# A change to a kernel

A Trainium2 kernel in Tile. Each change is traced through the code before it is run; then its result is given, and at the end why.

## The inputs

From the reference program:

~~~python
D_MODEL = 1024
BATCH = 1
SEQ = 1024
DEPTH = 1
EPS = 1e-6
N_BRANCH = 3
BRANCH_WIDTH = D_MODEL // 2
GLA_HEADS = 4
GLA_DV = BRANCH_WIDTH // GLA_HEADS
GLA_DK = GLA_DV // 2
GLA_RANK = 16
GLA_TAU = 16.0
GLA_CHUNK = 16
GLA_QK = GLA_HEADS * GLA_DK
GLA_V = GLA_HEADS * GLA_DV
SC_WIDTH = BRANCH_WIDTH
CONV_K = 3
DIL_PATTERNS = ((128, 1), (512, 4), (2048, 16))
DIL_GROUPS = len(DIL_PATTERNS)
DIL_HEADS = 4
DIL_HD = BRANCH_WIDTH // DIL_HEADS
DIL_W = DIL_GROUPS * DIL_HEADS * DIL_HD
DIL_BLOCK = 128
ROPE_THETA = 10000.0
D_FF = 2816
IN_SIZES = (GLA_QK, GLA_QK, GLA_V, GLA_V, GLA_RANK,
            SC_WIDTH, SC_WIDTH, SC_WIDTH,
            DIL_W, DIL_W, DIL_W)
IN_COLS = sum(IN_SIZES)
kernel_name = "hybrid_gated_gla_shortconv_dilated_attn"
_drawn_inputs = setup_inputs
def setup_inputs(seed: int = 0) -> dict:
    key = jax.random.key(seed)
    ks = jax.random.split(key, 24)
    f32 = jnp.float32
    def nrm(k, shape, scale):
        return jax.random.normal(k, shape, f32) * scale
    def gain(k, shape):
        return 1.0 + 0.02 * jax.random.normal(k, shape, f32)
    x = jax.random.normal(ks[0], (BATCH, SEQ, D_MODEL), f32)
    offset = jax.random.randint(ks[1], (BATCH, 1), 0, 4096, dtype=jnp.int32)
    positions = (offset + jnp.arange(SEQ, dtype=jnp.int32)[None, :]).astype(jnp.int32)
    return {
        "x": x,
        "positions": positions,
        "w_in": nrm(ks[2], (DEPTH, D_MODEL, IN_COLS), D_MODEL ** -0.5),
        "w_alpha_up": nrm(ks[3], (DEPTH, GLA_RANK, GLA_QK), GLA_RANK ** -0.5),
        "b_alpha": nrm(ks[4], (DEPTH, GLA_QK), 0.1),
        "gla_norm_g": gain(ks[5], (DEPTH, GLA_DV)),
        "sc_conv_w": nrm(ks[6], (DEPTH, CONV_K, SC_WIDTH), CONV_K ** -0.5),
        "w_gate": nrm(ks[7], (DEPTH, D_MODEL, N_BRANCH * D_MODEL), D_MODEL ** -0.5),
        "b_gate": nrm(ks[8], (DEPTH, N_BRANCH * D_MODEL), 0.02),
        "w_branch": nrm(ks[9], (DEPTH, N_BRANCH, BRANCH_WIDTH, D_MODEL), BRANCH_WIDTH ** -0.5),
        "w_mix_out": nrm(ks[10], (DEPTH, D_MODEL, D_MODEL), D_MODEL ** -0.5),
        "pre_mix_g": gain(ks[11], (DEPTH, D_MODEL)),
        "post_mix_g": gain(ks[12], (DEPTH, D_MODEL)),
        "pre_ffn_g": gain(ks[13], (DEPTH, D_MODEL)),
        "post_ffn_g": gain(ks[14], (DEPTH, D_MODEL)),
        "w_ff_gate": nrm(ks[15], (DEPTH, D_MODEL, D_FF), D_MODEL ** -0.5),
        "w_ff_up": nrm(ks[16], (DEPTH, D_MODEL, D_FF), D_MODEL ** -0.5),
        "ff_conv_w": nrm(ks[17], (DEPTH, CONV_K, D_FF), CONV_K ** -0.5),
        "ff_conv_b": nrm(ks[18], (DEPTH, D_FF), 0.02),
        "w_ff_down": nrm(ks[19], (DEPTH, D_FF, D_MODEL), D_FF ** -0.5),
    }
def setup_inputs(seed=0):
    import zlib
    import numpy as np
    out = dict(_drawn_inputs(seed))
    spreads = {}
    factors = {'b_alpha': 3.052,
     'gla_norm_g': 5.73,
     'b_gate': 8.0,
     'post_mix_g': 3.507,
     'pre_ffn_g': 3.299,
     'post_ffn_g': 4.964,
     'ff_conv_b': 4.892}
    for name, (base, spread) in spreads.items():
        noise = np.random.default_rng([zlib.crc32(name.encode()), seed]).standard_normal(out[name].shape)
        drawn = base * np.exp(spread * noise) if base else spread * noise
        out[name] = __import__('jax').numpy.asarray(drawn.astype(out[name].dtype))
    for name, factor in factors.items():
        out[name] = (out[name] * factor).astype(out[name].dtype)
    return out
~~~

## The kernel

This version passes the check below. Parts that the changes do not touch are left out, as marked.

~~~python
import math
from contextlib import ExitStack, nullcontext
import numpy as np
import concourse.bass as bass
from concourse import mybir
from concourse._compat import with_exitstack
F32 = mybir.dt.float32
F32R = mybir.dt.float32r
I32 = mybir.dt.int32
U8 = mybir.dt.uint8
AF = mybir.ActivationFunctionType
OP = mybir.AluOpType
T = 1024
D = 1024
FF = 2816
EPS = 1e-6
HD = 128
SCALE = HD ** -0.5
THETA = 10000.0
IN_COLS = 7696
COL_GQ, COL_GK, COL_GV, COL_GO, COL_A = 0, 256, 512, 1024, 1536
COL_SB, COL_SC, COL_SX = 1552, 2064, 2576
COL_DQ, COL_DK, COL_DV = 3088, 4624, 6160
NEG = -1.0e30
K_ID, K_MA, K_M2, K_INV = 0, 128, 384, 512
K_ALL = 513
M_ID, M_LV = 0, 128
M_ALL = 128 + 7 * 64
C_BG, C_SW, C_FW, C_FB, C_BA = 0, 24, 36, 102, 124
C_ALL = 126
# ... lines 31 to 48 left out
def two_pi_parts():
    parts, rest = [], 2.0 * math.pi
    for _ in range(5):
        e = math.floor(math.log2(rest))
        q = 2.0 ** (e - 5)
        v = math.floor(rest / q) * q
        parts.append(v)
        rest -= v
    parts.append(rest)
    return parts
@with_exitstack
def trunk(ctx: ExitStack, tc, x, positions, w_in, w_alpha_up, b_alpha, gla_norm_g, sc_conv_w,
# ... lines 61 to 63 left out
    V, S, G, PE = nc.vector, nc.scalar, nc.gpsimd, nc.tensor
    main = ctx.enter_context(tc.tile_pool(name="main", bufs=1))
    rawp = ctx.enter_context(tc.tile_pool(name="raw", bufs=3))
    wp = ctx.enter_context(tc.tile_pool(name="wp", bufs=2))
    sm = ctx.enter_context(tc.tile_pool(name="sm", bufs=2))
    psum = ctx.enter_context(tc.tile_pool(name="psum", bufs=1, space=bass.MemoryType.PSUM))
    dram = ctx.enter_context(tc.tile_pool(name="dram", bufs=1, space=bass.MemoryType.DRAM))
    def pt(tag, name):
        return psum.tile([128, 512], F32, name=name, tag=tag,
                         bufs={"g": 4, "s": 2, "t": 1, "o": 1}[tag])
    def slot(tag, shape, dt=F32, name=None):
        return main.tile(shape, dt, name=name or tag, tag=tag)
    d_sig = dram.tile([3 * D, T], F32, name="d_sig")
    d_ysc = dram.tile([512, T], F32, name="d_ysc")
    d_qk = dram.tile([2, 1536, T], F32, name="d_qk")
    d_gqk = dram.tile([512, T], F32, name="d_gqk")
    d_go = dram.tile([8, 128, 512], F32, name="d_go")
    d_v = dram.tile([3, T, 512], F32, name="d_v")
    d_x1 = dram.tile([T, D], F32, name="d_x1")
    d_act = dram.tile([FF, T], F32, name="d_act")
    d_st = [dram.tile([48, 128], F32, name=f"d_st{i}") for i in range(4)]
    d_c = [dram.tile([3, T], F32, name=f"d_c{i}") for i in range(4)]
    cst = main.tile([128, K_ALL], F32, name="cst")
# ... lines 87 to 90 left out
    mk = main.tile([128, M_ALL], U8, name="mk")
    identm = mk[:, :128]
    def row_bcast(dst, src, n, off=0):
        nc.sync.dma_start(dst, bass.AP(tensor=src.tensor, offset=src.offset + off, ap=[[0, 128], [1, n]]))
# ... lines 95 to 98 left out
    w_br2 = w_branch.rearrange("l b r c -> (l b r) c")
    w_mix2 = w_mix_out.rearrange("l r c -> (l r) c")
# ... lines 101 to 103 left out
    eps = main.tile([128, 1], F32, name="eps")
    V.memset(eps, EPS)
    S.activation(sm.tile([128, 1], F32, name="rq"), eps, AF.Sqrt)
    def rstd(ss, n, w=1):
        if w == 2:
            s1 = sm.tile([128, 1], F32, name="rs")
            V.tensor_tensor(s1, ss[:, :1], ss[:, 1:], op=OP.add)
            ss, w = s1, 1
        q = sm.tile([128, w], F32, name="rq")
        S.activation(q, ss, AF.Sqrt, bias=eps, scale=1.0 / n)
        v = sm.tile([128, w], F32, name="rv")
        V.tensor_scalar(v, ss, 1.0 / n, EPS, op0=OP.mult, op1=OP.add)
        r0 = sm.tile([128, w], F32, name="rr")
        V.reciprocal(r0, q)
        t = sm.tile([128, w], F32, name="rt")
# ... lines 119 to 124 left out
        r = sm.tile([128, w], F32, name="ro")
        V.tensor_tensor(r, r0, t, op=OP.mult)
        return r
    def split(h, l, src, eng=V):
        S.activation(h, src, AF.Copy)
        eng.tensor_tensor(l, src, h.bitcast(F32), op=OP.subtract)
    class W:
        pass
    def wload(aps, shape):
        raws = []
        for ap in aps:
            raws.append(rawp.tile([128, shape[0] // len(aps), shape[1]], F32, name="raw", tag="raw"))
            nc.sync.dma_start(raws[-1], ap)
        return raws
    def wunit(aps, shape, pool=None, raws=None, eng=V):
        u = W()
        a, n = shape
        if pool is None:
            u.h = wp.tile([128, a, n], F32R, name="wh", tag="wh")
            u.l = wp.tile([128, a, n], F32R, name="wl", tag="wl")
        else:
            u.h, u.l = pool
        step = a // len(aps)
        for i, ap in enumerate(aps):
            raw = raws[i] if raws else wload([ap], [step, n])[0]
            split(u.h[:, i * step:(i + 1) * step], u.l[:, i * step:(i + 1) * step], raw, eng)
        return u
    def cols_of(src, c0, n=256, k=8):
        v = src.rearrange("(k p) c -> p k c", p=128)
        h = k // 2
        return [v[:, :h, c0:c0 + n], v[:, h:k, c0:c0 + n]], [k, n]
    def wcols(src, c0, n=256, k=8):
        return wunit(*cols_of(src, c0, n, k))
    def gemm_row(ps, u, c0, kw, kx, xs, st, en):
        a, b = u.h[:, kw, c0:c0 + 128], u.l[:, kw, c0:c0 + 128]
        for h in range(2):
            PE.matmul(ps[h], a, xs[h][0][:, kx, :], start=st, stop=False)
        for h in range(2):
            PE.matmul(ps[h], a, xs[h][1][:, kx, :], start=False, stop=False)
        for h in range(2):
            PE.matmul(ps[h], b, xs[h][0][:, kx, :], start=False, stop=en)
    def gemm(wl_, c0, ks, xs, name):
        ps = [pt("g", f"{name}{h}") for h in range(2)]
        wh, wl = wl_
        nk = len(ks)
        for i, (kw, kx) in enumerate(ks):
            st, en = i == 0, i == nk - 1
            a = wh[:, kw, c0:c0 + 128]
            b = wl[:, kw, c0:c0 + 128]
            for h in range(2):
                PE.matmul(ps[h], a, xs[h][0][:, kx, :], start=st, stop=False)
            for h in range(2):
                PE.matmul(ps[h], a, xs[h][1][:, kx, :], start=False, stop=False)
            for h in range(2):
                PE.matmul(ps[h], b, xs[h][0][:, kx, :], start=False, stop=en)
        return ps
# ... lines 181 to 213 left out
    def seven(src, c0, B, Ts, tmp, dst, use):
# ... lines 215 to 219 left out
        for i in range(2):
            sets.append([wp.tile([128, 4, 4, 128], F32R, name=n, tag=n) for n in ("wh", "wl")])
# ... lines 222 to 224 left out
        G.tensor_tensor(s1, A21, A22, op=OP.add)
        split(*op(2), s1)
        G.tensor_tensor(s2, s1, A11, op=OP.subtract)
        split(*op(3), s2)
        G.tensor_tensor(s1, A12, s2, op=OP.subtract)
        split(*op(4), s1)
        G.tensor_tensor(A21, A11, A21, op=OP.subtract)
# ... lines 232 to 235 left out
        def prod(ps, a, b, first):
            for k in range(4):
                for n, (x, y) in enumerate(((0, 0), (0, 1), (1, 0))):
                    PE.matmul(ps, a[x][:, k], b[y][:, k], start=first and k == 0 and n == 0,
                              stop=k == 3 and n == 2, skip_group_check=not first)
        X, Y, Z = pt("g", "sX"), pt("s", "sY"), pt("g", "sZ")
# ... lines 242 to 246 left out
        V.tensor_tensor(c11, c11, Y, op=OP.add)
# ... lines 248 to 255 left out
        V.tensor_tensor(c12, c12, Z, op=OP.add)
        prod(X, op(5), tt(2), False)
        V.tensor_tensor(c22, c22, X, op=OP.add)
        use(0, 1, c12)
        use(1, 1, c22)
        def rest():
            prod(X, op(6), tt(3), False)
            use(1, 0, X)
        pending.append(rest)
    pending = []
    def last_product():
        while pending:
            pending.pop(0)()
    class Ring:
        def __init__(self, aps):
            self.aps, self.n = aps, 0
        def __call__(self, *_):
            self.n += 1
            return self.aps[(self.n - 1) % len(self.aps)]
    def halves_ring(tags=("t0", "t1", "t2")):
        ts = [slot(t, [128, 2, 512], name="ring") for t in tags]
        return Ring([t[:, i] for t in ts for i in range(2)])
    H = [[main.tile([128, 8, 512], F32R, name=f"H{h}{c}", tag=f"H{h}{c}") for c in "hl"] for h in range(2)]
    def to_channels(src, t, dst):
        hh, hl = dst[t // 4]
        c0 = (t % 4) * 128
        for q in range(2):
            p = pt("s", "tr")
            for k in range(4):
                PE.transpose(p[:, k * 128:(k + 1) * 128], src[:, (q * 4 + k) * 128:(q * 4 + k + 1) * 128], ident)
            pv = p.rearrange("p (k t) -> p k t", k=4)
            split(hh[:, q * 4:q * 4 + 4, c0:c0 + 128], hl[:, q * 4:q * 4 + 4, c0:c0 + 128], pv)
# ... lines 288 to 302 left out
    for t in range(8):
        xt = xg[t // 4][:, t % 4]
        ss = sm.tile([128, 1], F32, name="ss")
# ... lines 306 to 308 left out
        V.scalar_tensor_tensor(xt2, xt, r, gpre, op0=OP.mult, op1=OP.mult)
# ... lines 310 to 322 left out
    cols = main.tile([128, C_ALL], F32, name="cols")
# ... lines 324 to 326 left out
    ggl = main.tile([128, 128], F32, name="ggl")
    row_bcast(ggl, gla_norm_g, 128)
    wup = main.tile([32, 256], F32, name="wup")
# ... lines 330 to 333 left out
    TS = [slot(f"G{i}", [128, 2, 4, 512], F32R, name=f"T{i}") for i in range(4)]
    STMP = [fr[:, 3, :512], fr[:, 3, 512:]]
    def gate_out(dt):
        def use(i, l, c, to=None):
            d = dt + i
            o = to if to is not None else (ring() if (i, l) == (1, 0) else c)
            S.activation(o, c, AF.Sigmoid, bias=cols[:, C_BG + d:C_BG + d + 1])
            nc.sync.dma_start(d_sig[d * 128:(d + 1) * 128, l * 512:l * 512 + 512], o)
        return use
# ... lines 343 to 347 left out
        hs = lambda l: slice(l * 512, l * 512 + 512)
        def use_c(i, l, c):
            if (i, l) == (1, 0):
                S.activation(cx[1][:, hs(0)], c, AF.Copy)
        def use_x(i, l, c, jp=jp):
            V.tensor_tensor(cx[i][:, hs(l)], cx[i][:, hs(l)], c, op=OP.mult)
            if (i, l) in ((0, 1), (1, 0)):
                j = 2 * jp + i
                w = [cols[:, C_SW + 4 * a + j:C_SW + 4 * a + j + 1] for a in range(3)]
                S.activation(y[i], cx[i], AF.Copy, scale=w[2])
                V.scalar_tensor_tensor(y[i][:, 1:], cx[i][:, :T - 1], w[1], y[i][:, 1:], op0=OP.mult, op1=OP.add)
                V.scalar_tensor_tensor(y[i][:, 2:], cx[i][:, :T - 2], w[0], y[i][:, 2:], op0=OP.mult, op1=OP.add)
        def use_b(i, l, c, jp=jp):
            V.tensor_tensor(y[i][:, hs(l)], y[i][:, hs(l)], c, op=OP.mult)
            r = (2 * jp + i) * 128
            nc.sync.dma_start(d_ysc[r:r + 128, hs(l)], y[i][:, hs(l)])
# ... lines 364 to 368 left out
    pos = rawp.tile([128, T], I32, name="pos", tag="raw")
# ... lines 370 to 372 left out
    MAGIC = 1.5 * 2.0 ** 23
# ... lines 374 to 377 left out
    PI = 3.14159265
    V.tensor_scalar(nn, ang, PI, -2.0 * math.pi, op0=OP.is_gt, op1=OP.mult)
    V.tensor_tensor(ang, ang, nn, op=OP.add)
    V.tensor_scalar(nn, ang, -PI, 2.0 * math.pi, op0=OP.is_lt, op1=OP.mult)
    V.tensor_tensor(ang, ang, nn, op=OP.add)
# ... lines 383 to 391 left out
    DIL = (1, 4, 16)
    SW = Ring([fr[:, 2, :512], fr[:, 2, 512:]])
# ... lines 394 to 412 left out
    def gla_out(w):
        def use(i, l, c):
            o = ring() if (i, l) == (1, 0) else c
            if w == 0 or o is not c:
                S.activation(o, c, AF.Copy, scale=0.125 if w == 0 else 1.0)
            r = (2 * w + i) * 128
            nc.sync.dma_start(d_gqk[r:r + 128, l * 512:l * 512 + 512], o)
        return use
    seven(w_in2, COL_GQ, H, TS, STMP, ring, gla_out(0))
    seven(w_in2, COL_GK, H, TS, STMP, ring, gla_out(1))
    vops = Ring([wp.tile([128, 2, 4, 256], F32R, name=n, tag=n) for n in ("wh", "wl", "wh", "wl")])
    vsrc = [fr[:, i].rearrange("p (k c) -> p k c", k=4) for i in range(4)]
    vsrc = Ring(vsrc + [rawp.tile([128, 4, 256], F32, name="vsrc", tag="raw") for i in range(3)])
    vout = Ring([slot(t, [128, T], name="vout") for t in ("t0", "t1", "t2")])
    def seven_tok(g):
        v = w_in2.rearrange("(k p) c -> p k c", p=128)
        c0 = COL_DV + 512 * g
        A = {}
# ... lines 431 to 435 left out
        def op(src):
            o = vops()
            split(o[:, 0], o[:, 1], src)
            return o
        def add(o, a, b, how=OP.subtract):
            G.tensor_tensor(o, a, b, op=how)
            return o
        blk = lambda j, l: (H[l][0][:, 4 * j:4 * j + 4], H[l][1][:, 4 * j:4 * j + 4])
        tt = lambda i: (TS[i][:, 0], TS[i][:, 1])
        def prod(ps, a, b, first):
            for t in range(4):
                o = ps[t // 2][:, t % 2 * 256:t % 2 * 256 + 256]
                ts = slice(t * 128, t * 128 + 128)
                for k in range(4):
                    for n, (x, y) in enumerate(((0, 0), (1, 0), (0, 1))):
                        PE.matmul(o, b[y][:, k, ts], a[:, x, k], start=first and t % 2 == 0 and k == 0 and n == 0,
                                  stop=k == 3 and n == 2, skip_group_check=not first or t % 2 == 1)
        def copy(c, ps):
            for h in range(2):
                S.activation(c[:, h * 512:h * 512 + 512], ps[h], AF.Copy)
        def plus(c, ps):
            for h in range(2):
                V.tensor_tensor(c[:, h * 512:h * 512 + 512], c[:, h * 512:h * 512 + 512], ps[h], op=OP.add)
        def store(c, i, l):
            nc.sync.dma_start(d_v[g, l * 512:l * 512 + 512, i * 256:i * 256 + 256].rearrange("(t p) e -> p t e", p=128),
                              c.rearrange("p (t e) -> p t e", t=4))
        X = [pt("g", "vX") for h in range(2)]
# ... lines 463 to 466 left out
        Y = [pt("s", "vY") for h in range(2)]
# ... lines 468 to 470 left out
        Z = [pt("g", "vZ") for h in range(2)]
# ... lines 472 to 484 left out
        def rest():
            prod(X, o, tt(3), False)
            c21 = vout()
            copy(c21, X)
            store(c21, 1, 0)
# ... lines 490 to 494 left out
    PQ = slot("G1", [128, 4, T], name="gPQ")
    for j in range(4):
        nc.sync.dma_start(qk[:, j], d_gqk[j * 128:(j + 1) * 128])
    wa_raw = rawp.tile([128, 8, 16], F32, name="wa_raw", tag="raw")
    wa = rawp.tile([128, 8, 32], F32R, name="wa", tag="raw")
# ... lines 500 to 527 left out
    G.memset(PQ[:, 2:4], 0.0)
    gv = slot("G3", [128, 8, 512], name="gv")
    gsg = Ring([t[:, i] for t in (slot("t0", [128, 2, 512], name="sg0"), slot("t1", [128, 2, 512], name="sg1"))
                for i in range(2)])
    def tok_piece(u, name, tp):
        p = pt("g", name).rearrange("p (a c) -> p a c", a=2)
        for a in range(2):
            t = 2 * tp + a
            hh, hl = H[t // 4]
            cs = slice((t % 4) * 128, (t % 4) * 128 + 128)
            for k in range(8):
                PE.matmul(p[:, a], hh[:, k, cs], u.h[:, k], start=k == 0, stop=False)
                PE.matmul(p[:, a], hh[:, k, cs], u.l[:, k], start=False, stop=False)
                PE.matmul(p[:, a], hl[:, k, cs], u.h[:, k], start=False, stop=k == 7)
        return p
    def pieces():
# ... lines 544 to 548 left out
        for n in range(2):
            u = wcols(w_in2, COL_GO + n * 256)
            for tp in (2, 3, 0, 1):
                p = tok_piece(u, "gop", tp)
                sg = gsg()
                S.activation(sg, p.rearrange("p a c -> p (a c)"), AF.Silu)
                s4 = sg.rearrange("p (a e) -> p a e", e=128)
                G.tensor_tensor(s4, s4, ggl[:, None, :].to_broadcast([128, 4, 128]), op=OP.mult)
                nc.sync.dma_start(d_go[n * 4 + tp], sg)
                yield
    Sb = slot("G2", [128, 8, 4, 128], name="Sb")
    G.memset(Sb, 0.0)
    lv = slot("G4", [128, 4, T], name="lv")
    G.memset(lv, 0.0)
    qkf = qk.rearrange("p a t -> p (a t)")
    PQf = PQ.rearrange("p a t -> p (a t)")
    lvf = lv.rearrange("p a t -> p (a t)")
    def gla_diag():
        for bp in range(4):
            for w in range(2):
                bs = slice(w * 64, w * 64 + 64)
                p = pt("s", "gd").rearrange("p (c i) -> p c i", i=128)
                for c in range(4):
                    ts = slice((2 * bp + c // 2) * 128, (2 * bp + c // 2) * 128 + 128)
                    PE.matmul(p[:, c], qk[bs, 2 + c % 2, ts], qk[bs, c % 2, ts], start=True, stop=True)
                V.copy_predicated(Sb[:, 2 * bp:2 * bp + 2].rearrange("p b (a w) i -> p w (b a) i", w=2)[:, w],
                                  identm[:, None, :].to_broadcast([128, 4, 128]), p)
    def gla_level(l):
# ... lines 577 to 599 left out
        for bp in range(4):
            p = pt("s", "gs").rearrange("p (c i) -> p c i", i=128)
            for c in range(4):
                b, a = 2 * bp + c // 2, c % 2
                PE.matmul(p[:, c], ks[:, a, b * 128:b * 128 + 128],
                          lvf[:, (a * 8 + b) * 128:(a * 8 + b) * 128 + 128], start=True, stop=True)
            o = Sb[:, 2 * bp:2 * bp + 2].rearrange("p b h (n w s) -> p (b h) n w s", w=2, s=s)[:, :, :, 1]
            V.copy_predicated(o, m[:, None].to_broadcast([128, 8, 64 // s, s]),
# ... lines 608 to 613 left out
        for _ in range(2 if l else 3):
            next(more, None)
    for _ in more:
        pass
    def again(src, j, hi, lo, eng=V):
        raw = rawp.tile([128, T], F32, name="yr", tag="raw")
        nc.sync.dma_start(raw, src[j * 128:(j + 1) * 128])
        split(hi, lo, raw, eng)
    yh, yl, zh, zl = [main.tile([128, 4, T], F32R, name=f"y{t}", tag=t) for t in ("H0h", "H0l", "H1h", "H1l")]
    for j in range(4):
        again(d_ysc, j, zh[:, j], zl[:, j], G if j < 2 else V)
    b4 = slot("G4", [128, 4, T], name="dE")
    wps = Ring([wp.tile([128, 2, 4, 256], F32R, name=n, tag=n) for n in ("wh", "wl")])
    m01 = [wp.tile([128, 2, T], F32, name="m01", tag=n) for n in ("wh", "wl")]
    m01 = [t[:, i] for t in m01 for i in range(2)] + [b4[:, i] for i in range(4)]
    dec = sm.tile([128, 2, 8], F32, name="dec", bufs=1)
    S.activation(PQ[:, :2], PQ[:, :2], AF.Exp, scale=1.0 / 16.0)
# ... lines 631 to 642 left out
    ssg = sm.tile([128, 32], F32, name="ssg", bufs=1)
    state = None
    states = slot("t2", [128, 2, 2, 128], name="states")
    for b in range(8):
        po = [pt(tag, "go")[:, :256].rearrange("p (a e) -> p a e", a=2) for tag in "ot"]
        for h in range(4):
            bs = slice((h % 2) * 64, (h % 2) * 64 + 64)
            p = po[h % 2][:, h // 2]
            PE.matmul(p, Sb[:, b, h], gv[:, b, h * 128:h * 128 + 128], start=True, stop=b == 0)
            if b:
                PE.matmul(p, qk[bs, h // 2, b * 128:b * 128 + 128], state[bs, h // 2], start=False, stop=True)
        if b < 7:
            p2 = pt("s", "gst")[:, :256].rearrange("p (a e) -> p a e", a=2)
            for h in range(4):
                bs = slice((h % 2) * 64, (h % 2) * 64 + 64)
                PE.matmul(p2[bs, h // 2], kin[:, b, h * 64:h * 64 + 64], gv[:, b, h * 128:h * 128 + 128],
                          start=True, stop=True)
            new = states[:, b % 2]
            for a in range(2):
# ... lines 662 to 673 left out
    for n in range(2):
        for tp in range(4):
            sg = gsg()
            nc.sync.dma_start(sg, d_go[n * 4 + tp])
            y4 = gv[:, 2 * tp:2 * tp + 2, n * 256:n * 256 + 256].rearrange("p b (h e) -> p b h e", h=2)
            r4 = rg.rearrange("p (b h) -> p b h", h=4)[:, 2 * tp:2 * tp + 2, 2 * n:2 * n + 2]
            V.tensor_tensor(y4, y4, r4[:, :, :, None].to_broadcast([128, 2, 2, 128]), op=OP.mult)
            sgv = sg.rearrange("p (a c) -> p a c", a=2)
            G.tensor_tensor(sgv, sgv, gv[:, 2 * tp:2 * tp + 2, n * 256:n * 256 + 256], op=OP.mult)
            pT = pt("s", "yT")
# ... lines 684 to 687 left out
            split(yh[:, 2 * n:2 * n + 2, ts], yl[:, 2 * n:2 * n + 2, ts], pT.rearrange("p (h t) -> p h t", h=2))
    b0 = slot("G0", [128, 4, T], name="dA")
    b1 = slot("G1", [128, 4, T], name="dB")
    b2 = slot("G2", [128, 4, T], name="dC")
    b3 = slot("G3", [128, 4, T], name="dD")
    QK = Ring([b0[:, i] for i in range(4)] + [b1[:, i] for i in range(2)])
    VB = Ring([b2[:, i] for i in range(4)])
    OT = [b3[:, i] for i in range(4)] + [b1[:, i] for i in (2, 3)]
    SP = [slot(t, [128, 2, 512], name="sp") for t in ("t0", "t2")]
    SP = Ring([t[:, i] for t in SP for i in range(2)])
    PTs = slot("t1", [128, 2, 512], name="pts")
    def own(ap, g, h=None):
        return ap if g == 0 else ap.rearrange("p (m r) -> p r m", r=DIL[g])
    ORDER = [(j, g) for j in range(4) for g in (0, 1, 2)]
    qs, ks, vs = [[None] * 12 for _ in range(3)]
    def load_qk(n, w):
        j, g = ORDER[n]
        dst = QK()
        r = (g * 4 + j) * 128
        if g == 2 and w == 0:
            for h in range(2):
                nc.sync.dma_start(dst.rearrange("p (r h m) -> p h r m", h=2, r=16)[:, h],
                                  d_qk[w, r:r + 128, h * 512:h * 512 + 512].rearrange("p (r m) -> p r m", r=16))
        else:
            nc.sync.dma_start(dst, d_qk[w, r:r + 128])
        (qs, ks)[w][n] = dst
# ... lines 714 to 727 left out
    def keys(x, g, b0, b1):
        if g == 0:
            return x[:, b0 * 128:b1 * 128]
        if g == 1:
            return x.rearrange("p (h r m) -> p r h m", h=2, r=4)[:, b0 // 2, b0 % 2:b0 % 2 + b1 - b0]
        return x.rearrange("p (h r m) -> p r h m", h=2, r=16)[:, 2 * b0:2 * b0 + 2]
    stats = [None] * 4
    steps = {}
    def place(s):
        return (s // 4, s % 4, *ORDER[s // 4])
    def scores(s):
        n, bp, j, g = place(s)
        if s % 12 == 0:
            stats[j] = sm.tile([128, 48], F32, name="st", bufs=3)
# ... lines 742 to 746 left out
        for bb in range(2):
            b = 2 * bp + bb
            lo = 0 if prev[bb] else 128
            PE.matmul(ps[:, bb, lo:], q[:, b * 128:b * 128 + 128] if g == 2 else keys(q, g, b, b + 1), keys(k, g, b - 1 + lo // 128, b + 1), start=True, stop=True)
        for bb in range(2):
            b = 2 * bp + bb
# ... lines 753 to 757 left out
            nm = sm.tile([128, 1], F32, name="nm", bufs=4)
# ... lines 759 to 762 left out
    def turn(s):
        sb, prev = steps[s]
        pT = pt("to"[s % 2], "pT")
        parts = [(bb, w) for bb in range(2) for w in range(2) if w == 1 or prev[bb]]
        for i, (bb, w) in enumerate(parts):
            PE.transpose(pT[:, i * 128:i * 128 + 128], sb[:, bb, w * 128:w * 128 + 128], ident)
        S.activation(PTs[:, s % 2, :len(parts) * 128], pT[:, :len(parts) * 128], AF.Copy)
        steps[s] = parts, prev
    def values(s):
# ... lines 772 to 776 left out
        for i, (bb, w) in enumerate(parts):
            b = 2 * bp + bb
            c = (b % 4) * 128
            PE.matmul(po[:, c:c + 128], vs[n][:, b - 1 + w], PTs[:, s % 2, i * 128:i * 128 + 128],
                      start=w == 0 or not prev[bb], stop=w == 1)
        if bp % 2 == 1:
            ot = OT[j % 2 * 3 + g]
# ... lines 784 to 789 left out
    def combine(j):
# ... lines 791 to 797 left out
        R = RR[:, :768].rearrange("p (g s i) -> p g s i", g=3, s=2)
# ... lines 799 to 810 left out
        V.tensor_tensor(as_(M, 2), as_(M, 2), tok(2, 0), op=OP.max)
# ... lines 812 to 819 left out
        V.tensor_tensor(as_(Dn, 2), as_(Dn, 2), tok(2, 1), op=OP.add)
# ... lines 821 to 829 left out
        E = V if j == 3 else G
        for g in range(3):
            if g == 2 and j == 3:
                break
            E.tensor_tensor(ot[g], ot[g], cbs[g], op=OP.mult)
# ... lines 835 to 848 left out
    def branch_unit(b, dp):
        u = W()
        o = wps()
        u.h, u.l = o[:, 0], o[:, 1]
        late = b == 2 and dp == 1
        raw = late_raw if late else rawp.tile([128, 4, 256], F32, name="raw", tag="raw")
        late or nc.sync.dma_start(raw, w_br2[b * 512:b * 512 + 512].rearrange("(k p) c -> p k c", p=128)[:, :, dp * 256:dp * 256 + 256])
        split(u.h, u.l, raw, V if b == 1 and dp < 2 or b == 2 and dp < 2 else G)
        return u
    EARLY = 20
    PACE = [1] * 16 + [0, 1] * 16
    STEP = ("pe",)
    ALL = ("pe", "v", "s", "g", "d")
    FINAL = "c p 0 p x c 1 p y p c c c p p 2 c p p c p p c z c c c c"
    units, sigs = {}, {}
    def ahead(i):
        if i < 24 and i not in sigs:
            b, d = (1, 0, 2)[i // 8], i % 8
            if d % 2 == 0:
                units[i // 2] = branch_unit(b, d // 2)
            sigs[i] = SG() if b == 2 else rawp.tile([128, T], F32, name="sg", tag="raw")
            nc.sync.dma_start(sigs[i], d_sig[b * D + d * 128:b * D + (d + 1) * 128])
    def proj(i0, X, first):
        for d in range(8):
            i = i0 + d
            b = (1, 0)[i // 8]
            ahead(i)
            u, sg = units[i // 2], sigs[i]
            ps = [pt("g", f"p{b}{h}") for h in range(2)]
            for k in range(4):
                gemm_row(ps, u, d % 2 * 128, k, k, X, k == 0, k == 3)
                if k == 1 and i < 15:
                    ahead(i + 1)
                if k < 3:
                    yield
            o = m01[d] if first else sg
            for h in range(2):
                hs = slice(h * 512, h * 512 + 512)
                V.tensor_tensor(o[:, hs], sg[:, hs], ps[h], op=OP.mult)
            if not first:
                (V if d == 7 else G).tensor_tensor(m01[d], m01[d], sg, op=OP.add)
            yield
    places = {}
    def filler():
        yield from proj(0, halves_of(zh, zl), True)
        t = [main.tile([128, 4, T], F32, name=f"c{t}", tag=t) for t in ("H1h", "H1l")]
        places["cb"] = [t[0][:, i] for i in range(2)]
        places["rr"] = t[0][:, 2]
        places["vt"] = t[0][:, 3]
        places["yd"] = [t[1][:, i] for i in range(4)]
        yield from proj(8, halves_of(yh, yl), False)
    rest = filler()
    for i in range(EARLY):
        with tc.issue_after(ins.ins) if i else nullcontext():
            next(rest)
    for n in range(2):
# ... lines 905 to 907 left out
    ENGINES = dict(pe=mybir.EngineType.PE, v=V.engine, s=S.engine, g=G.engine, d=nc.sync.engine)
    last = {}
    def queued(f, *a, on=("pe",)):
        n0 = len(nc.cur_bb.bb.instructions)
        with ExitStack() as es:
            for e in on:
                if e in last:
                    es.enter_context(tc.issue_after(last[e]))
            f(*a)
        for i in nc.cur_bb.bb.instructions[n0:]:
            for e in on:
                if i.engine == ENGINES[e]:
                    last[e] = i
    queued(scores, 0)
    queued(scores, 1)
    queued(next, rest)
    queued(scores, 2)
    queued(next, rest)
    queued(turn, 0)
    sums = []
    for s in range(48):
        if s < 47:
            queued(turn, s + 1, on=STEP)
        if PACE[s]:
            queued(next, rest, None, on=STEP)
        if s + 3 < 48:
            queued(scores, s + 3, on=STEP)
        queued(values, s, on=STEP)
        for _ in range(PACE[s] - 1):
            queued(next, rest, None, on=STEP)
        n = s // 4 + 2
        if s % 4 == 0 and n < 12:
            load_qk(n, 0)
            load_qk(n, 1)
            load_v(n)
        if s % 12 == 11:
            sums.append(combine(s // 12))
        if sums and places and s < 47:
            queued(next, sums[0], None, on=STEP)
            if sums[0].gi_frame is None:
                sums.pop(0)
    SG = Ring([b1[:, 0], b1[:, 1], slot("t1", [128, T], name="m2"), slot("t2", [128, T], name="m2")])
    late_raw = slot("t0", [128, 4, 256], name="raw")
    nc.sync.dma_start(late_raw, w_br2[1024:1536].rearrange("(k p) c -> p k c", p=128)[:, :, 256:512])
    dh = slot("G0", [128, 4, T], F32R, name="dh")
    dl = slot("G2", [128, 4, T], F32R, name="dl")
    X2 = halves_of(dh, dl)
    for c in sums[:-1]:
        for _ in c:
            pass
    done = sums[-1]
    for what in FINAL.split():
        if what == "c":
            queued(next, done, None, on=ALL)
        elif what == "p":
            queued(next, rest, None, on=ALL)
        elif what in "xyz":
            queued(ahead, 16 + "xyz".index(what), on=ALL)
        else:
            i = int(what)
            queued(split, dh[:, i], dl[:, i], places["yd"][i], on=ALL)
    for _ in rest:
        raise ValueError
    Mg = [[main.tile([128, 8, 512], F32R, name=f"M{h}{c}", tag=f"H{h}{c}") for c in "hl"] for h in range(2)]
    def merge(d, ps, what=(0, 1)):
        m = sigs[16 + d]
        for i in what:
            for h in range(2):
                hs = slice(h * 512, h * 512 + 512)
                if i == 0:
                    V.tensor_tensor(m[:, hs], m[:, hs], ps[h], op=OP.mult)
                else:
                    V.tensor_tensor(m[:, hs], m[:, hs], m01[d][:, hs], op=OP.add)
                    split(Mg[h][0][:, d], Mg[h][1][:, d], m[:, hs])
    ahead(19)
    first = [[pt(t, "p2") for t in tags] for tags in ("gg", "gg", "ss", "to")]
    for ks_ in (range(3), range(3, 4)):
        for d in range(4):
            for k in ks_:
                gemm_row(first[d], units[8 + d // 2], d % 2 * 128, k, k, X2, k == 0, k == 3)
            if ks_[0] == 3:
                merge(d, first[d], (0,))
    for d in range(4):
        merge(d, None, (1,))
        ahead(20 + d)
    for d in range(4, 8):
        ps = gemm((units[8 + d // 2].h, units[8 + d // 2].l), d % 2 * 128, [(k, k) for k in range(4)], X2, "p2")
        merge(d, ps)
    v = w_mix2.rearrange("(k p) c -> p k c", p=128)
    mixw = [[None, None], [None, None]]
    def mix_unit(n, i, tag=None):
        pool = None
        if tag:
            w = slot(tag, [128, 2, 4, 512], F32R, name="mw")
            pool = w[:, 0], w[:, 1]
        mixw[n][i] = wunit([v[:, 4 * i + 2 * j:4 * i + 2 * j + 2, n * 512:n * 512 + 512] for j in range(2)], [4, 512],
                           pool=pool)
    mix_unit(0, 0)
    mix_unit(0, 1, "G3")
    mix_unit(1, 0)
    mix_unit(1, 1, "G4")
    gb = slot("G2", [128, 4, T], name="gb")
    row_bcast(gb[:, 0], post_mix_g, D)
    row_bcast(gb[:, 1], pre_ffn_g, D)
    F = [None, None]
    def mix_tile(t):
        hh, hl = Mg[t // 4]
        cs = slice((t % 4) * 128, (t % 4) * 128 + 128)
        ps = [pt("g", "mx") for n in range(2)]
        for n, k in [(n, k) for n in range(2) for k in range(8)]:
            wh, wl = mixw[n][k // 4].h[:, k % 4], mixw[n][k // 4].l[:, k % 4]
            PE.matmul(ps[n], hh[:, k, cs], wh, start=k == 0, stop=False)
            PE.matmul(ps[n], hh[:, k, cs], wl, start=False, stop=False)
            PE.matmul(ps[n], hl[:, k, cs], wh, start=False, stop=k == 7)
        return ps
    def norms(t, ps):
# ... lines 1024 to 1026 left out
        ss2 = sm.tile([128, 2], F32, name="ss2")
# ... lines 1028 to 1034 left out
        V.tensor_tensor(x1, x1, xt, op=OP.add)
        nc.sync.dma_start(d_x1[t * 128:(t + 1) * 128], x1)
        ss = sm.tile([128, 1], F32, name="ss")
        S.activation(h2, x1, AF.Square, accum_out=ss)
        r = rstd(ss, D)
        V.scalar_tensor_tensor(h2, x1, r, gb[:, 1], op0=OP.mult, op1=OP.mult)
        return h2
    def into_channels(t, h2):
        if t == 0:
            F[0] = [slot("G0", [128, 8, 512], F32R, name="F0h"), slot("G1", [128, 8, 512], F32R, name="F0l")]
        if t == 4:
            F[1] = [main.tile([128, 8, 512], F32R, name=f"F1{c}", tag=f"H0{c}") for c in "hl"]
        to_channels(h2, t, F)
    ps = mix_tile(0)
    for t in range(8):
        h2 = norms(t, ps)
        if t < 7:
            ps = mix_tile(t + 1)
        into_channels(t, h2)
    NCH = 11
    fb = slot("G2", [128, 4, T], name="fb")
    FT = [slot(t, [128, 2, 4, 512], F32R, name="FT") if t[0] == "G" else
          main.tile([128, 2, 4, 512], F32R, name="FT", tag=t) for t in ("H1h", "H1l", "G4", "G3")]
    def conv(ft, y, ps, hs=(0, 1)):
        w = [cols[:, C_FW + 22 * a + ft:C_FW + 22 * a + ft + 1] for a in range(3)]
        for h in hs:
            yy = y[:, h * 512:h * 512 + 512]
            S.activation(yy, ps[h], AF.Copy, scale=w[2])
            V.scalar_tensor_tensor(yy[:, 1:], ps[h][:, :511], w[1], yy[:, 1:], op0=OP.mult, op1=OP.add)
            V.scalar_tensor_tensor(yy[:, 2:], ps[h][:, :510], w[0], yy[:, 2:], op0=OP.mult, op1=OP.add)
            if h:
                V.scalar_tensor_tensor(yy[:, :1], ps[0][:, 511:], w[1], yy[:, :1], op0=OP.mult, op1=OP.add)
                V.scalar_tensor_tensor(yy[:, :2], ps[0][:, 510:], w[0], yy[:, :2], op0=OP.mult, op1=OP.add)
            S.activation(yy, yy, AF.Gelu_apprx_tanh, bias=cols[:, C_FB + ft:C_FB + ft + 1])
# ... lines 1069 to 1071 left out
    def gate_or_value(c, h, ps):
        f = c % 2
        if c < 2:
            pg[f][h] = ps
            conv(f, ys[f], pg[f], (h,))
        else:
            hs = slice(h * 512, h * 512 + 512)
            V.tensor_tensor(ys[f][:, hs], ys[f][:, hs], ps, op=OP.mult)
            if h:
                nc.sync.dma_start(d_act[f * 128:(f + 1) * 128], ys[f])
    gemm_by_part(first, F, "fg", 512, gate_or_value, [["g", "g", "t", "o"]] * 2)
    block_sums(F, fb, FT)
    ring = halves_ring()
    yring = Ring([fb[:, i] for i in (0, 1, 3)])
    STMP = [fb[:, 2, :512], fb[:, 2, 512:]]
    for c in range(1, NCH):
        got = {}
        y = [yring(), yring()]
        def use_g(i, l, ap, c=c, y=y, got=got):
            got[i, l] = ap
            if (i, l) in ((0, 1), (1, 0)):
                conv(2 * c + i, y[i], (got[i, 0], got[i, 1]))
        def use_u(i, l, ap, c=c, y=y):
            hs = slice(l * 512, l * 512 + 512)
            V.tensor_tensor(y[i][:, hs], y[i][:, hs], ap, op=OP.mult)
            if (i, l) in ((0, 1), (1, 0)):
                r = (2 * c + i) * 128
                nc.sync.dma_start(d_act[r:r + 128], y[i])
        seven(w_fg2, c * 256, F, FT, STMP, ring, use_g)
        seven(w_fu2, c * 256, F, FT, STMP, ring, use_u)
    last_product()
    acc = [main.tile([128, 2, 4, 512], F32, name="acc", tag=t) for t in ("H1h", "H1l")]
    C11, C12, C21, C22 = [t[:, i] for t in acc for i in range(2)]
    srcs = []
    for t in ("G0", "G1", "H0h"):
        u = slot(t, [128, 2, 2, 2, 512], name="src")
        srcs.append([u[:, i] for i in range(2)])
    tmps = [slot(t, [128, 2, 512], name="tmp") for t in ("t0", "t1", "t2")]
    pairs = Ring([(*u, t[:, 0], t[:, 1]) for u, t in zip(srcs, tmps)])
    places = [wp.tile([128, 4, 512], F32R, name=n, tag=n) for n in ("wh", "wl")]
    fb = slot("H0l", [128, 2, 4, 512], F32R, name="ops")
    places += [fb[:, i] for i in range(2)]
    places += [wp.tile([128, 4, 512], F32R, name=n, tag=n) for n in ("wh", "wl")]
    for t in ("G2", "G4", "G3"):
        fb = slot(t, [128, 2, 4, 512], F32R, name="ops")
        places += [fb[:, i] for i in range(2)]
    places = Ring(places)
    gpost = rawp.tile([128, D], F32, name="gpost", tag="raw")
    row_bcast(gpost, post_ffn_g, D)
    last_x1, order, taken = [], [], {}
    LEAD = 3
    behind = []
    def finish(t, ys):
        xt = rawp.tile([128, D], F32, name="x1r", tag="raw") if t < 4 else last_x1[t - 4]
        nc.sync.dma_start(xt, d_x1[t * 128:(t + 1) * 128])
        ss2 = sm.tile([128, 2], F32, name="ss2")
        for n in (1, 0):
            S.activation(pt("t", "sq"), ys[n], AF.Square, accum_out=ss2[:, n:n + 1])
        r = rstd(ss2, D, 2)
        for n in range(2):
            ns = slice(n * 512, n * 512 + 512)
            V.scalar_tensor_tensor(ys[n], ys[n], r, gpost[:, ns], op0=OP.mult, op1=OP.mult)
            (V if t >= 6 else G).tensor_tensor(ys[n], ys[n], xt[:, ns], op=OP.add)
            nc.sync.dma_start(out2[t * 128:(t + 1) * 128, ns], ys[n])
    def down(cs, first, last):
# ... lines 1137 to 1144 left out
        def operands(i, j):
            a, b, s, t = src[j]
            a11, a21, a12, a22 = a[:, 0, 0], a[:, 0, 1], a[:, 1, 0], a[:, 1, 1]
            b11, b12, b21, b22 = b[:, 0, 0], b[:, 0, 1], b[:, 1, 0], b[:, 1, 1]
            def sub(o, x, y, eng=G, op=OP.subtract):
                if eng is not G:
                    eng.tensor_tensor(o, x, y, op=op)
                    return
                with tc.issue_after(behind[0].ins) if behind else nullcontext():
                    behind[:] = [eng.tensor_tensor(o, x, y, op=op)]
            eb = V if first else G
            if i == 1:
# ... lines 1157 to 1176 left out
        def product(i):
            ops = []
            order.append(i)
            for j in range(n):
                o = places()
                for x, p in enumerate(operands(i, j)):
                    with tc.issue_after(taken[order[-1 - LEAD]].ins) if len(order) > LEAD and order[-1 - LEAD] in taken else nullcontext():
                        split(o[:, 2 * x], o[:, 2 * x + 1], p)
                ops.append(o)
            return ops
        def tile(ps, ops, t, start):
            ts = slice(t * 128, t * 128 + 128)
            for j, o in enumerate(ops):
                for x, (a, b) in enumerate(((0, 2), (0, 3), (1, 2))):
                    PE.matmul(ps, o[:, a, ts], o[:, b], start=start and j == 0 and x == 0,
                              stop=j == n - 1 and x == 2, skip_group_check=not start)
        def into(c, t, ps, fresh=False):
            if first and fresh:
                return S.activation(c[:, t], ps, AF.Copy)
            return V.tensor_tensor(c[:, t], c[:, t], ps, op=OP.add)
        if last:
            last_x1[:] = [src[j][i][:, f].rearrange("p a t -> p (a t)") for j in range(2) for f in (1, 0) for i in range(2)][:4]
        X = [pt("g", "fX") for t in range(4)]
        side = lambda: [pt(tag, "fZ") for tag in ("s", "s", "t", "o")]
        o = product(1)
        for t in range(4):
            tile(X[t], o, t, True)
            taken[1] = into(C11, t, X[t], True)
        o = product(2)
        Y = side()
        for t in range(4):
            tile(Y[t], o, t, True)
            taken[2] = into(C11, t, Y[t])
        o = product(5)
        Z = side()
        for t in range(4):
            tile(Z[t], o, t, True)
            taken[5] = into(C22, t, Z[t], True)
        o = product(6)
        for t in range(4):
            tile(X[t], o, t, False)
            taken[6] = into(C12, t, X[t], True)
        o = product(3)
        for t in range(4):
            tile(Z[t], o, t, False)
            taken[3] = into(C12, t, Z[t])
            if last:
                finish(t, (C11[:, t], C12[:, t]))
        o7, o4 = product(7), product(4)
        def p7(t):
            tile(X[t], o7, t, False)
            taken[7] = into(C22, t, X[t])
        p7(0)
        for t in range(4):
            if t < 3:
                p7(t + 1)
            tile(X[t], o4, t, False)
            taken[4] = into(C21, t, X[t], True)
            if last:
                finish(4 + t, (C21[:, t], C22[:, t]))
    down([0, 1], True, False)
    down([2, 3, 4], False, False)
    down([5, 6, 7], False, False)
    down([8, 9, 10], False, True)
_INS = ['x', 'positions', 'w_in', 'w_alpha_up', 'b_alpha', 'gla_norm_g', 'sc_conv_w', 'w_gate', 'b_gate',
        'w_branch', 'w_mix_out', 'pre_mix_g', 'post_mix_g', 'pre_ffn_g', 'post_ffn_g',
        'w_ff_gate', 'w_ff_up', 'ff_conv_w', 'ff_conv_b', 'w_ff_down']
_OUTS = [((1, 1024, 1024), 'float32')]
def kernel(**inputs):
# ... lines 1246 to 1252 left out
    for name, a in given:
        arrays[f"in_{name}_dram"] = a
        args.append(nc.dram_tensor(f"in_{name}_dram", a.shape, mybir.dt.from_np(a.dtype), kind="ExternalInput").ap())
    for i, (shape, dtype) in enumerate(_OUTS):
        dt = mybir.dt.from_np(np.dtype(dtype))
        args.append(nc.dram_tensor(f"out_{i}_dram", shape, dt, kind="ExternalOutput").ap())
    with _tile.TileContext(nc) as tc:
        trunk(tc, *args)
    r = _run(nc, [arrays], core_ids=[0])
    return r.results[0]["out_0_dram"]
~~~

## The check

Each version is built for the chip and then run in the instruction-level simulator with its race detector on. The run must end, and the outputs must be finite and agree with the reference within bounds. A version can fail by a data race, a semaphore race, a deadlock, NaN or inf, wrong values, a read of memory that it has not written, or a refusal by the build. The simulator fills memory that was never written with NaN and refuses most reads of bytes that still belong to an earlier tile. Tile gives a tile its slot at its first write; tiles of one tag take their slots in the order in which the code first writes them, while other ready work may be reordered; a deadlock over slots is found when the kernel is built.

## Change 1, to the kernel above

~~~diff
--- before.py
+++ after.py
@@ -859,13 +859,13 @@
     PACE = [1] * 16 + [0, 1] * 16
     STEP = ("pe",)
     ALL = ("pe", "v", "s", "g", "d")
-    FINAL = "c p 0 p x c 1 p y p c c c p p 2 c p p c p p c z c c c c"
+    FINAL = "c p 0 p x c 1 p y p c c c p p 2 c p p c p p z c c c c c"
     units, sigs = {}, {}
-    def ahead(i):
-        if i < 24 and i not in sigs:
-            b, d = (1, 0, 2)[i // 8], i % 8
-            if d % 2 == 0:
-                units[i // 2] = branch_unit(b, d // 2)
+    def ahead(i, gate=True):
+        b, d = (1, 0, 2)[i // 8], i % 8
+        if d % 2 == 0 and i // 2 not in units:
+            units[i // 2] = branch_unit(b, d // 2)
+        if gate and i not in sigs:
             sigs[i] = SG() if b == 2 else rawp.tile([128, T], F32, name="sg", tag="raw")
             nc.sync.dma_start(sigs[i], d_sig[b * D + d * 128:b * D + (d + 1) * 128])
     def proj(i0, X, first):
@@ -886,7 +886,7 @@
                 hs = slice(h * 512, h * 512 + 512)
                 V.tensor_tensor(o[:, hs], sg[:, hs], ps[h], op=OP.mult)
             if not first:
-                (V if d == 7 else G).tensor_tensor(m01[d], m01[d], sg, op=OP.add)
+                G.tensor_tensor(m01[d], m01[d], sg, op=OP.add)
             yield
     places = {}
     def filler():
@@ -948,7 +948,7 @@
                 sums.pop(0)
     SG = Ring([b1[:, 0], b1[:, 1], slot("t1", [128, T], name="m2"), slot("t2", [128, T], name="m2")])
     late_raw = slot("t0", [128, 4, 256], name="raw")
-    nc.sync.dma_start(late_raw, w_br2[1024:1536].rearrange("(k p) c -> p k c", p=128)[:, :, 256:512])
+    queued(nc.sync.dma_start, late_raw, w_br2[1024:1536].rearrange("(k p) c -> p k c", p=128)[:, :, 256:512], on=ALL)
     dh = slot("G0", [128, 4, T], F32R, name="dh")
     dl = slot("G2", [128, 4, T], F32R, name="dl")
     X2 = halves_of(dh, dl)
@@ -977,9 +977,15 @@
                 if i == 0:
                     V.tensor_tensor(m[:, hs], m[:, hs], ps[h], op=OP.mult)
                 else:
-                    V.tensor_tensor(m[:, hs], m[:, hs], m01[d][:, hs], op=OP.add)
+                    (G if d < 5 else V).tensor_tensor(m[:, hs], m[:, hs], m01[d][:, hs], op=OP.add)
                     split(Mg[h][0][:, d], Mg[h][1][:, d], m[:, hs])
-    ahead(19)
+    v = w_mix2.rearrange("(k p) c -> p k c", p=128)
+    mixw = [[None, None], [None, None]]
+    late, early = [[wp.tile([128, 4, 512], F32R, name=n, tag=n) for n in ("wh", "wl")] for _ in range(2)]
+    def mix_unit(n, i, pool, eng):
+        mixw[n][i] = wunit([v[:, 4 * i + 2 * j:4 * i + 2 * j + 2, n * 512:n * 512 + 512] for j in range(2)], [4, 512],
+                           pool=pool, eng=eng)
+    queued(ahead, 19, on=ALL)
     first = [[pt(t, "p2") for t in tags] for tags in ("gg", "gg", "ss", "to")]
     for ks_ in (range(3), range(3, 4)):
         for d in range(4):
@@ -987,25 +993,22 @@
                 gemm_row(first[d], units[8 + d // 2], d % 2 * 128, k, k, X2, k == 0, k == 3)
             if ks_[0] == 3:
                 merge(d, first[d], (0,))
-    for d in range(4):
-        merge(d, None, (1,))
-        ahead(20 + d)
+                if d == 1:
+                    queued(ahead, 20, False, on="d")
+    mw = slot("G3", [128, 2, 4, 512], F32R, name="mw")
+    with tc.issue_after(last["d"]):
+        mix_unit(0, 1, (mw[:, 0], mw[:, 1]), G)
+        for d in range(4):
+            merge(d, None, (1,))
+            ahead(20 + d)
+        mix_unit(0, 0, early, G)
     for d in range(4, 8):
         ps = gemm((units[8 + d // 2].h, units[8 + d // 2].l), d % 2 * 128, [(k, k) for k in range(4)], X2, "p2")
         merge(d, ps)
-    v = w_mix2.rearrange("(k p) c -> p k c", p=128)
-    mixw = [[None, None], [None, None]]
-    def mix_unit(n, i, tag=None):
-        pool = None
-        if tag:
-            w = slot(tag, [128, 2, 4, 512], F32R, name="mw")
-            pool = w[:, 0], w[:, 1]
-        mixw[n][i] = wunit([v[:, 4 * i + 2 * j:4 * i + 2 * j + 2, n * 512:n * 512 + 512] for j in range(2)], [4, 512],
-                           pool=pool)
-    mix_unit(0, 0)
-    mix_unit(0, 1, "G3")
-    mix_unit(1, 0)
-    mix_unit(1, 1, "G4")
+        if d == 5:
+            mw = slot("G1", [128, 2, 4, 512], F32R, name="mw")
+            mix_unit(1, 1, (mw[:, 0], mw[:, 1]), V)
+    mix_unit(1, 0, late, V)
     gb = slot("G2", [128, 4, T], name="gb")
     row_bcast(gb[:, 0], post_mix_g, D)
     row_bcast(gb[:, 1], pre_ffn_g, D)
@@ -1041,7 +1044,7 @@
         return h2
     def into_channels(t, h2):
         if t == 0:
-            F[0] = [slot("G0", [128, 8, 512], F32R, name="F0h"), slot("G1", [128, 8, 512], F32R, name="F0l")]
+            F[0] = [slot("G0", [128, 8, 512], F32R, name="F0h"), slot("G4", [128, 8, 512], F32R, name="F0l")]
         if t == 4:
             F[1] = [main.tile([128, 8, 512], F32R, name=f"F1{c}", tag=f"H0{c}") for c in "hl"]
         to_channels(h2, t, F)
@@ -1054,7 +1057,7 @@
     NCH = 11
     fb = slot("G2", [128, 4, T], name="fb")
     FT = [slot(t, [128, 2, 4, 512], F32R, name="FT") if t[0] == "G" else
-          main.tile([128, 2, 4, 512], F32R, name="FT", tag=t) for t in ("H1h", "H1l", "G4", "G3")]
+          main.tile([128, 2, 4, 512], F32R, name="FT", tag=t) for t in ("H1h", "H1l", "G1", "G3")]
     def conv(ft, y, ps, hs=(0, 1)):
         w = [cols[:, C_FW + 22 * a + ft:C_FW + 22 * a + ft + 1] for a in range(3)]
         for h in hs:
@@ -1103,7 +1106,7 @@
     acc = [main.tile([128, 2, 4, 512], F32, name="acc", tag=t) for t in ("H1h", "H1l")]
     C11, C12, C21, C22 = [t[:, i] for t in acc for i in range(2)]
     srcs = []
-    for t in ("G0", "G1", "H0h"):
+    for t in ("G0", "G4", "H0h"):
         u = slot(t, [128, 2, 2, 2, 512], name="src")
         srcs.append([u[:, i] for i in range(2)])
     tmps = [slot(t, [128, 2, 512], name="tmp") for t in ("t0", "t1", "t2")]
@@ -1112,7 +1115,7 @@
     fb = slot("H0l", [128, 2, 4, 512], F32R, name="ops")
     places += [fb[:, i] for i in range(2)]
     places += [wp.tile([128, 4, 512], F32R, name=n, tag=n) for n in ("wh", "wl")]
-    for t in ("G2", "G4", "G3"):
+    for t in ("G2", "G1", "G3"):
         fb = slot(t, [128, 2, 4, 512], F32R, name="ops")
         places += [fb[:, i] for i in range(2)]
     places = Ring(places)
~~~

### Trace

1. The diff, in order.
 - FINAL: `z` moves ahead of one `c`.
 - `ahead`: the `i < 24` guard goes, a `gate` flag appears, and a unit is built when `i // 2 not in units`.
 - `proj`: the last `m01[7]` add moves from V to G.
 - The `late_raw` load goes through `queued` on ALL.
 - `merge`: the m01 add runs on G for d < 5.
 - `v`, `mixw`, `mix_unit` move up. Two wp pairs `late, early` (tags wh, wl) are named early.
 - `ahead(19)` is queued. `ahead(20, False)` comes after d == 1. Mix weights load earlier, into G3, `early`, G1 and `late`.
 - F0l moves to G4, FT to G1, the `down` sources to G4 and the `down` operands to G1.

2. FINAL. The old string has 12 `c` and 10 `p`; the new one has `c`, `c`, `c c c`, `c`, `c` and five at the end, 12 again, and 10 `p`. So `for _ in rest: raise ValueError` sees the same number of steps. All ten `p` precede `z` in both strings. `z` is `ahead(18)`: units[9] from `late_raw`, written to the second `wps` place, whose last readers are the matmuls of units[7] in `proj` (i = 14, 15), traced in earlier `p` steps. Its gate goes to t1, held before by `PTs`, whose last printed reader is `values(47)`, traced before FINAL. With `on=ALL`, the later `c` steps queue behind these instructions; nothing that `z` waits for is in a later printed step. The body of `combine` is partly left out, so its last step cannot be checked line by line against t1.

3. `ahead` without the guard. Could an index reach 24, where `(1, 0, 2)[i // 8]` fails? Callers give i and i+1 with i < 15, 16 to 18, 19, 20, and `20 + d` with d < 4, so at most 23. First trips: `ahead(0)` builds units[0] and sigs[0]; `ahead(1)` has d odd and builds only sigs[1]; a repeated call does nothing. `ahead(20, False)` builds units[10] only; the later `ahead(20)` skips the unit and takes the gate. The SG order stays 16, 17, 18, 19, 20, so sigs[20] is `b1[:, 0]`, 21 is `b1[:, 1]`, 22 is t1 and 23 is t2.

4. units[10]. `o = wps()` gives the first place, which holds units[8]. The readers of units[8] are `gemm_row(first[d], units[8 + d // 2], ...)` for d = 0, 1, with k 0 to 2 in the first pass and k = 3 in the second. The new call stands after `merge(1, ..)` in the second pass, when all eight uses have been traced; d = 2, 3 read units[9] in the other place. The overwrite is an ordinary write after read on one tile, which the tracker orders. `on="d"` iterates over the one character "d", a key of ENGINES, so `last["d"]` becomes the raw load. `late` inside `branch_unit` is a local, so the outer list of that name does not disturb it.

5. `queued(nc.sync.dma_start, late_raw, ...)`. `last` has no "d" yet, and `if e in last` skips it. Afterwards "d" is recorded, so `last["d"]` exists at `tc.issue_after(last["d"])`. The edges run from later SP instructions to an earlier one; no cycle comes from them. `late_raw` needs t0, held by `SP`, whose uses in the turns precede.

6. G operands. The `m01[7]` add has m01 (G4) and sg (raw pool), all SBUF. The `merge` add with i == 1 has `m` (b1, t1, t2) and `m01` (wh/wl or G4), all SBUF. The PSUM factor `ps[h]` appears only in the i == 0 branch, which stays on V. The Trainium skill states that GpSimd cannot access PSUM; no new G operand lies there. `split(..., G)` for the mix weights subtracts raw and a bitcast SBUF tile, also legal. The following `split` reads `m` on S and V; these are tracked dependencies across engines.

7. `late` and `early`. Both are tile() calls before any write; is the order late-then-early a deadlock? Slots come at first write. Each of wh and wl has 2 slots: one held by a `wps` tile, one by an m01 tile (m01[0], [1] in wh; [2], [3] in wl). First written is `early`, in `mix_unit(0, 0, early, G)`, after `merge(0..3, None, (1,))`, the last readers of m01[0..3]. So early takes those slots with no later traced reader pending. `late` is first written after the loop, when gemm d = 7 has read units[11], so it takes the `wps` slots. The order of first writes, early then late, matches the releases. Had `early` been written before merge(3), it would have waited on later-traced readers; the code places it after. Shapes: [128, 4, 512] is 8192 bytes, the same as [128, 2, 4, 256]. `step` is 2, raw is [128, 2, 512], and the halves 0:2 and 2:4 cover all four.

8. G3 for `mix_unit(0, 1)`. G3 was `b3`, used as OT[0..3]. Its readers sit in `values` and `combine`, all run in FINAL or in the loop over `sums[:-1]`. No printed line after that names `b3` or OT; `merge` names sigs, m01, Mg. The new write therefore has only earlier readers to wait for.

9. G1 for `mix_unit(1, 1)`, written when d == 5. G1 is `b1`, whose parts 0 and 1 carry sigs[20] and sigs[21]. `merge(4)` and `merge(5)` are the last to use them, and both precede `if d == 5`. d = 6, 7 use t1 and t2. Parts 2 and 3 were OT. A write at d == 4 would have met sigs[21] still live; at 5 it does not.

10. Raw ring of three: unit 10, mix01 a, b, unit 11 (from `ahead(22)`), mix00 a, b, mix11 a, b, mix10 a, b. The release of each needs its split. Unit 10 waits for `first[1]`, unit 11 for `first[3]` at k = 3, mix00 for merge(3), mix11 for merge(5), mix10 for gemm d = 7. The eight `first` banks are four g, two s, t and o, so PE needs no merge before finishing `first`. gemm d = 4 takes g banks after `merge(0, .., (0,))`. It needs units[10], whose raw comes first. Every wait points to something earlier in the trace, so the chain closes without a loop.

11. The gates under `issue_after`. sigs[20] overwrites `b1[:, 0]` after `merge(0, None, (1,))` has split it, as `ahead(20 + d)` stands after `merge(d, ...)` in the loop.

12. The swap of G1 and G4. `m01[4..7]` in `b4` (G4) are read last in `merge(7)`; F0l is first written in `into_channels(0)`, traced later. `mixw[1][1]` in G1 is read to `mix_tile(7)`; FT, now in G1, is first written in lines traced after the tile loop. In `down`, the sources take G0, G4 and H0h, which held F0h, F0l and F1h; the operands take G2, G1 and G3, which held fb and FT. No printed line still puts two live tiles on one of these tags. Each is 16384 bytes, so space does not grow. Lines 1069 to 1071, `block_sums` and `gemm_by_part` are partly left out; the calls printed pass F, fb and FT as objects.

13. Names: `v` is bound before `mix_unit` runs and is not rebound at that level before the last call. `mw` is passed by value of its slices, so rebinding it for G1 does not alter mixw[0][1]. `mix_tile` reads mixw[n][k // 4] with all four filled: (0,1), (0,0), (1,1), (1,0). Arithmetic is unchanged apart from the engine.

14. Weighing. No certain fault appears. The riskiest new access is the early first write of `early` into the wh and wl slots while `wps` still lives; it is closed by the order of `merge(d, None, (1,))` before `mix_unit(0, 0, early, G)`. Next is G1, closed by `if d == 5`. What remains is a slot deadlock through unseen steps of `combine`. The forecast is a pass.

Verdict before the run: it passes the check (chance of passing: 83 in 100).

### Result

The version passed the check.

## Why change 1 passed

A near version deadlocked:

~~~text
DeadlockException: Deadlock detected!
Tile wh_10358 (needed by I-10362, InstActivation from kernel.py::129) is waiting for a slot of tag 'wh' (without tag= or offset=, a tile's tag is its name) of pool 'wp' (bufs=2); all of that tag's slots are held by wh_9215, wh_9217.
Tile raw_10374 (needed by I-10375, InstDMACopy from kernel.py::137) is waiting for a slot of tag 'raw' (without tag= or offset=, a tile's tag is its name) of pool 'raw' (bufs=3); all of that tag's slots are held by raw_10360, raw_10364, raw_10370.
Tile src_13283 (needed by I-13300, InstDMACopy from kernel.py::1147) is waiting for a slot of tag 'G0' of pool 'main' (bufs=1); all of that tag's slots are held by F0h_9678.
[cut]
~~~

From that version to this one:

~~~diff
--- before.py
+++ after.py
@@ -1045,5 +1045,5 @@
     def into_channels(t, h2):
         if t == 0:
-            F[0] = [slot("G0", [128, 8, 512], F32R, name="F0h"), slot("G1", [128, 8, 512], F32R, name="F0l")]
+            F[0] = [slot("G0", [128, 8, 512], F32R, name="F0h"), slot("G4", [128, 8, 512], F32R, name="F0l")]
         if t == 4:
             F[1] = [main.tile([128, 8, 512], F32R, name=f"F1{c}", tag=f"H0{c}") for c in "hl"]
@@ -1058,5 +1058,5 @@
     fb = slot("G2", [128, 4, T], name="fb")
     FT = [slot(t, [128, 2, 4, 512], F32R, name="FT") if t[0] == "G" else
-          main.tile([128, 2, 4, 512], F32R, name="FT", tag=t) for t in ("H1h", "H1l", "G4", "G3")]
+          main.tile([128, 2, 4, 512], F32R, name="FT", tag=t) for t in ("H1h", "H1l", "G1", "G3")]
     def conv(ft, y, ps, hs=(0, 1)):
         w = [cols[:, C_FW + 22 * a + ft:C_FW + 22 * a + ft + 1] for a in range(3)]
@@ -1107,5 +1107,5 @@
     C11, C12, C21, C22 = [t[:, i] for t in acc for i in range(2)]
     srcs = []
-    for t in ("G0", "G1", "H0h"):
+    for t in ("G0", "G4", "H0h"):
         u = slot(t, [128, 2, 2, 2, 512], name="src")
         srcs.append([u[:, i] for i in range(2)])
@@ -1116,5 +1116,5 @@
     places += [fb[:, i] for i in range(2)]
     places += [wp.tile([128, 4, 512], F32R, name=n, tag=n) for n in ("wh", "wl")]
-    for t in ("G2", "G4", "G3"):
+    for t in ("G2", "G1", "G3"):
         fb = slot(t, [128, 2, 4, 512], F32R, name="ops")
         places += [fb[:, i] for i in range(2)]
~~~

The easiest place to break is F0l's slot. `into_channels(0, h2)` runs after `mix_tile(1)` but before `mix_tile(2)` to `mix_tile(7)`, and its `split` first writes F0l. The change moves `mixw[1][1]` into G1, where `wh, wl = mixw[n][k // 4]...` reads it until `mix_tile(7)`. So F0l must not take G1. The line `slot("G4", [128, 8, 512], F32R, name="F0l")` keeps it right: G4 held m01[4..7], last read in `merge(7, ps)`, before the tile loop. Before this change the roles were swapped: the mix weight in G4, F0l in G1.

The near version differs at this line by leaving F0l in G1. F0l then waits for a release that needs `mix_tile(7)`. Likely the two "s" banks of `tr` stay held by tile 0's splits, so later tiles stall and `mix_tile(7)` never comes; the h2 allocation is not printed.

The printed part of the message does not name F0l or G1. It fits, though: F0h_9678 still holds G0, and wh_9215 and wh_9217, likely `early` and `late`, were never released. The rule, a slot taken at first write and released after the last use, is the stated Tile behaviour; the message shows the waits. That deadlock came at build, so no program existed.

On a chip. No chip run of this version is shown, and a pass in the simulator leaves that open.

The trace in hindsight. Step 12 decided it: F0l in G4 after `merge(7)`, `mixw[1][1]` in G1 read to `mix_tile(7)`. It did not spell out that F0l in G1 would be written mid-loop, and step 14 ranked the wh/wl order above it, naming for G1 only `if d == 5`.

Step 8 is false in "all run in FINAL or in the loop over `sums[:-1]`": `values` and some `combine` steps run in `for s in range(48)`. They are still earlier than the G3 write, so its conclusion stands.

Steps 2 and 8 leaned on the left-out `combine`, and step 12 on left-out lines after the tile loop. The pass settles those doubts for the simulator: z before a `c`, and the t1, G3 and wh/wl slots.

To carry over. When a change moves a long-lived weight tile to another tag with one slot, list every later tile of that tag and check that its first write comes after the weight's last reader in the code, or that this reader does not wait for that write, including writes inside the loop that still reads the weight.
